# A change to a kernel

A Trainium2 kernel in raw Bass. Each change is traced through the code before it is run; then its result is given, and at the end why.

## The inputs

From the reference program:

~~~python
D_MODEL = 2048
BATCH = 1
SEQ = 256
DEPTH = 1
GRID_W = 64
N_META = 16
EPS = 1e-6
NEG_INF = -1e30
NA_HEADS = 8
NA_HEAD_DIM = 128
NA_WIN_ROWS = 8
NA_WIN_COLS = 16
NA_COL_BLOCK = 16
NA_KEY_COLS = NA_COL_BLOCK + NA_WIN_COLS
MLA_HEADS = 8
MLA_Q_RANK = 512
MLA_KV_RANK = 256
MLA_NOPE_DIM = 128
MLA_ROPE_DIM = 64
MLA_V_DIM = 128
MLA_QK_DIM = MLA_NOPE_DIM + MLA_ROPE_DIM
ROPE_THETA = 10000.0
Q_BLOCK = 128
D_FF = 5632
CONV_W = 3
NA_WIDTH = NA_HEADS * NA_HEAD_DIM
MLA_WIDTH = MLA_HEADS * MLA_V_DIM
D_MIX = NA_WIDTH + MLA_WIDTH
IN_COLS = 3 * NA_WIDTH + MLA_Q_RANK + MLA_KV_RANK + MLA_ROPE_DIM
IN_SPLITS = [NA_WIDTH, 2 * NA_WIDTH, 3 * NA_WIDTH, 3 * NA_WIDTH + MLA_Q_RANK, 3 * NA_WIDTH + MLA_Q_RANK + MLA_KV_RANK]
HEAD_DIM = 128
MOBA_HEADS = 8
MOBA_BLOCK = 256
MOBA_TOPK = 3
MOBA_Q_CHUNK = 32
SB_HEADS = 8
SB_Q_BLOCK = 128
POOL_WINDOWS = (2, 4, 8, 16)
POOL_GROUPS = len(POOL_WINDOWS)
POOL_GROUP = 256
POOL_WIDTH = POOL_GROUP * POOL_GROUPS
N_BRANCH = 3
def setup_inputs(seed=0):
    out = dict(first_inputs(seed))
    for name, value in second_inputs(seed + 1).items():
        if name != "x":
            out[name + "_2"] = value
    return out
def setup_inputs(seed=0):
    import zlib
    import numpy as np
    out = dict(_drawn_inputs(seed))
    spreads = {}
    factors = {'conv_b': 8.0,
     'norm_mix_2': 6.208,
     'norm_ffn_2': 17.829,
     'pool_scale_2': 8.0,
     'norm_final_2': 7.919,
     'rel_bias_2': 4.884}
    for name, (base, spread) in spreads.items():
        noise = np.random.default_rng([zlib.crc32(name.encode()), seed]).standard_normal(out[name].shape)
        drawn = base * np.exp(spread * noise) if base else spread * noise
        out[name] = __import__('jax').numpy.asarray(drawn.astype(out[name].dtype))
    for name, factor in factors.items():
        out[name] = (out[name] * factor).astype(out[name].dtype)
    return out
~~~

## The kernel

This version passes the check below. Parts that the changes do not touch are left out, as marked.

~~~python
from contextlib import ExitStack
import numpy as np
import concourse.bass as bass
from concourse import mybir
F32 = mybir.dt.float32
F32R = mybir.dt.float32r
ACT = mybir.ActivationFunctionType
ALU = mybir.AluOpType
AX_X = mybir.AxisListType.X
P = 128
D = 2048
DB = D // P
META = 16
SEQ = 256
L = META + SEQ
Q0 = META - 2
NQ = L - Q0
QT = 3
QR = NQ // QT
KR = -(-L // 3)
KR2 = L - 2 * KR
LN_EXP = "natural_log_exp_and_others"
HEADS = 8
EPS = 1e-6
NEG = -1e30
FF = 5632
FFB = FF // P
GRID = 64
ROWS = SEQ // GRID
RPR, RPW = 15, 2 * GRID - 1
ROPE = 64
CQB, CKVB = 4, 2
MLA_QK = 192
WINDOWS = (2, 4, 8, 16)
DISTS = 2 * SEQ - 1
COPIES = 32
BUCKETS = 32
GC = 512
CE = 1024
RING = 4
WARM = 7
AHEAD = 2
CD = DB // 2
CF = FFB // 2
CH = HEADS // 2
VEC_SIZES = dict(mix_g=DB, ffn_g=DB, conv_w=3 * FFB, conv_b=FFB, cq_g=CQB, ckv_g=CKVB, na_q_g=1,
                 na_k_g=1, q_nope_g=1, q_rope_g=1, k_nope_g=1, k_rope_g=1, out_g=DB, mix2_g=DB,
                 ffn2_g=DB, final_g=DB, pool_scale=HEADS)
VEC = {name: sum(list(VEC_SIZES.values())[:i]) for i, name in enumerate(VEC_SIZES)}
NVEC = sum(VEC_SIZES.values())
class At:
    def __init__(self, n=0, g=0):
        self.n, self.g = n, g
    def past(self, chunks, groups):
        return At(self.n + chunks, self.g + groups)
class Turn:
    def __init__(self, at, i, chunks, groups):
        assert chunks % RING == 0
        self.first, self.i, self.chunks, self.groups = at, i, chunks, groups
def chunks_behind(at, j=0):
    return at.n + j if isinstance(at, At) else at.i * at.chunks + (at.first.n + j)
def groups_behind(at, per, j=0):
    return at.g * per + j if isinstance(at, At) else at.i * (at.groups * per) + (at.first.g * per + j)
def shifted(at, chunks, groups):
    if isinstance(at, At):
        return at.past(chunks, groups)
    return Turn(at.first.past(chunks, groups), at.i, at.chunks, at.groups)
def slot_of(at, j):
    return (at.n + j if isinstance(at, At) else at.first.n + j) % RING
def loads_of_slot(at, j):
    if isinstance(at, At):
        return (at.n + j) // RING + 1
    return at.i * (at.chunks // RING) + ((at.first.n + j) // RING + 1)
def build(nc, hT, wts, vecs, ident, ones, tril, triu, cos_sin, rp, meta_b, na_mask, relT, onehot,
          neg, inv_count, out):
    NCH = wts.shape[0]
    dist_dram = nc.dram_tensor("distances", (COPIES, HEADS, DISTS + 1), F32, kind="Internal").ap()
    with ExitStack() as ctx:
        def sb(name, shape, dt=F32):
            return ctx.enter_context(nc.sbuf_tensor(name, shape, dt))
        def sem(name):
            return ctx.enter_context(nc.semaphore(name))
        h = sb("h", [P, DB, L])
        xh = sb("xh", [P, DB, L], F32R)
        xl = sb("xl", [P, DB, L], F32R)
        raw = sb("raw", [P, RING, CE])
        whi = sb("whi", [P, RING, CE], F32R)
        wlo = sb("wlo", [P, RING, CE], F32R)
        vec = sb("vec", [P, NVEC])
        ident_s = sb("ident_s", [P, P])
# ... lines 91 to 100 left out
        BIG = 90496
        arena = (nc.sbuf_usable_end - BIG) // 32 * 32
        assert nc.sbuf_base <= arena
        def at(name, offset, shape, dt=F32):
            return nc.alloc_sbuf_tensor_at(name, shape, dt, offset=arena + offset)
# ... lines 106 to 158 left out
        SBN = 3 * P
        sbz = at("sbz", 16384, [P, SBN])
        sbl = at("sbl", 17920, [P, SBN])
        sbs = at("sbs", 19456, [P, SBN])
        sbv = at("sbv", 20992, [P, 2, P])
        sbkv = at("sbkv", 22016, [P, 2, SEQ])
        tril_s = at("tril_s", 24064, [P, P])
        triu_s = sb("triu_s", [P, P])
        invc = sb("invc", [P, 4, META])
        ych = at("ych", 24576, [P, HEADS, SEQ], F32R)
        ycl = at("ycl", 32768, [P, HEADS, SEQ], F32R)
        ybh = at("ybh", 40960, [P, HEADS, SEQ], F32R)
        ybl = at("ybl", 49152, [P, HEADS, SEQ], F32R)
        msum = at("msum", T0, [P, DB, SEQ])
        mh = at("mh", 0, [P, DB, SEQ], F32R)
        ml = at("ml", T0, [P, DB, SEQ], F32R)
        acc = ctx.enter_context(nc.psum_tensor("acc", [P, 4, 512], F32))
        aux = ctx.enter_context(nc.psum_tensor("aux", [P, 4, 512], F32))
        cos_s, sin_s, kpe, kpe_sq = (tab[:, k, :] for k in range(4))
        kpe_g = quad_b[0:ROPE, 3, :]
        raw_landed = [sem(f"raw_landed{s}") for s in range(RING)]
        hi_ready, lo_ready = sem("hi_ready"), sem("lo_ready")
        chunk_used = sem("chunk_used")
        block_done = sem("block_done")
        bank_free = sem("bank_free")
        vec_landed, consts_landed, eps_ready = sem("vec_landed"), sem("consts_landed"), sem("eps_ready")
        h_landed = [sem(f"h_landed{q}") for q in range(4)]
        warm_ready = sem("warm_ready")
        xh_ready = sem("xh_ready")
        sq_ready, sq_used = sem("sq_ready"), sem("sq_used")
        x_ready = sem("x_ready")
        ss_ready, ss_sum, rs_ready = sem("ss_ready"), sem("ss_sum"), sem("rs_ready")
        lat_hi, lat_ready, lat_sum, lat_rs = sem("lat_hi"), sem("lat_ready"), sem("lat_sum"), sem("lat_rs")
        silu_in, silu_out = sem("silu_in"), sem("silu_out")
        act_hi, act_ready = sem("act_hi"), sem("act_ready")
        bias_landed, bias_masked, bias_free = sem("bias_landed"), sem("bias_masked"), sem("bias_free")
        dist_landed, dist_sum, dist_ready, dist_stored = (
            sem("dist_landed"), sem("dist_sum"), sem("dist_ready"), sem("dist_stored"))
        mask_landed, tables_landed = sem("mask_landed"), sem("tables_landed")
        pool_step, pool_ready = sem("pool_step"), sem("pool_ready")
        yb_hi, gate_out = sem("yb_hi"), sem("gate_out")
        m_sum, m_hi, m_ready = sem("m_sum"), sem("m_hi"), sem("m_ready")
        hg_ready, out_ready, stored = sem("hg_ready"), sem("out_ready"), sem("stored")
        STEPS = ("sqn", "sq", "sqa", "vc", "sums", "rs", "qk", "vtp", "vt", "scores", "sx", "exp", "p", "pt", "ptc", "ptd", "pv", "out", "done")
        S = {k: {s: sem(f"{k}_{s}") for s in STEPS} for k in ("na", "mla", "moba")}
        SB = {s: sem(f"sb_{s}") for s in ("copy", "z", "v", "zs", "ln", "sp", "cum", "u", "exp", "a", "pv", "out", "done")}
        class Att:
            def __init__(self, kind, rows, tiles, keys, key_rows, scale, sx, pt, vt, osq, small, ss):
                self.sx, self.pt, self.vt, self.osq, self.small, self.ss = sx, pt, vt, osq, small, ss
                self.kind, self.rows, self.tiles, self.keys, self.scale = kind, rows, tiles, keys, scale
                self.nq = rows * tiles
                self.kt = [(k // key_rows, k, min(key_rows, keys - k)) for k in range(0, keys, key_rows)]
                self.s = S[kind]
        NA = Att("na", QR, QT, L, KR, float(P) ** -0.5, sx_na, pt_na, vt_na, osq_na, small_na, ss_na)
        MLA = Att("mla", QR, QT, L, KR, float(MLA_QK) ** -0.5, sx, pt, vt, osq, small, ss)
        MOBA = Att("moba", P, SEQ // P, SEQ, P, float(P) ** -0.5, sx, pt, vt, osq, small, ss)
        AT_CQ = At()
        AT_CKV = AT_CQ.past(CD, 1)
        AT_QUP = AT_CKV.past(CD, 1)
        AT_KVUP = AT_QUP.past(6, 3)
        AT_QKV = AT_KVUP.past(4, 4)
        AT_OUTB = AT_QKV.past(6 * CD, 6)
        AT_OUTA = AT_OUTB.past(4 * CH, 4)
        AT_FFN = AT_OUTA.past(4 * CH, 4)
        AT_DOWN = AT_FFN.past(11 * 2 * CD, 22)
        AT_IN2 = AT_DOWN.past(4 * CF, 4)
        AT_IN2S = AT_IN2.past(6 * CD, 6)
        AT_MERGEA = AT_IN2S.past(8 * CD, 8)
        AT_POOL = AT_MERGEA.past(4 * (CD + CH), 8)
        AT_MERGE = AT_POOL.past(2, 2)
        AT_OUT2 = AT_MERGE.past(4 * 2 * (CD + CH), 16)
        AT_FFN2 = AT_OUT2.past(4 * CD, 4)
        AT_DOWN2 = AT_FFN2.past(11 * 2 * CD, 22)
        AT_END = AT_DOWN2.past(4 * CF, 4)
        assert nc.sbuf_base <= arena
        assert AT_END.n + RING == NCH
        NCONST = 3 * 16
        NA_DMAS = 7
        MOBA_LOADS = 2 * (P // COPIES) * 16
        def flat(ap):
            return ap.rearrange("p e n -> p (e n)")
        block = ctx.enter_context(nc.Block())
        @block.sync
        def _(sp):
            def load(n, slot):
                sp.dma_start(raw[:, slot, :], wts[bass.ds(n, 1)].rearrange("c p f -> p (c f)"))\
                    .then_inc(raw_landed[slot], 16)
            sp.dma_start(vec[:], vecs).then_inc(vec_landed, 16)
            def load_h(q):
                sp.dma_start(h[:, 4 * q:4 * q + 4, :], hT[:, 4 * q:4 * q + 4, :]).then_inc(h_landed[q], 16)
            load_h(0)
            load(0, 0)
            sp.wait_ge(h_landed[0], 16)
            load(1, 1)
            load_h(1)
            load(2, 2)
            sp.wait_ge(h_landed[1], 16)
            load_h(2)
            load(3, 3)
            load_h(3)
            for dst, src in ((ones_s[:], ones), (ident_s[:], ident), (tab[:, 0:2, :], cos_sin)):
                sp.dma_start(dst, src).then_inc(consts_landed, 16)
            with sp.Fori(1, NCH // RING) as i:
                for s in range(RING):
                    sp.wait_ge(lo_ready, i * RING + (s + 1 - RING))
                    load(i * RING + s, s)
            for q in range(4):
                sp.wait_ge(out_ready, q + 1)
                sp.dma_start(out[:, 4 * q:4 * q + 4, :], h[:, 4 * q:4 * q + 4, META:L]).then_inc(stored, 16)
            sp.wait_ge(stored, 64)
        @block.gpsimd
        def _(pool):
            pool.dma_start(onehot_s[:], onehot).then_inc(dist_landed, 16)
            pool.dma_start(neg_s[:], neg).then_inc(dist_landed, 16)
            pool.dma_start(relT_s[:], relT).then_inc(dist_landed, 16)
            pool.dma_start(triu_s[:], triu).then_inc(tables_landed, 16)
            pool.dma_start(invc[:], inv_count).then_inc(tables_landed, 16)
            pool.wait_ge(dist_ready, 1)
            pool.dma_start(dist_dram.rearrange("c h d -> h c d"), dist.unsqueeze(1).to_broadcast([HEADS, COPIES, DISTS + 1]))\
                .then_inc(dist_stored, 16)
            pool.wait_ge(chunk_used, AT_QKV.n)
            pool.dma_start(mask_s[0:QR], na_mask).then_inc(mask_landed, 16)
            pool.memset(bias[:], 0.0).then_inc(bias_free, 1)
            pool.wait_ge(mask_landed, 16)
            with pool.Fori(0, HEADS) as i:
                pool.wait_ge(bias_free, i + 1)
                pool.dma_start(bias[0:QR, :, 0:META], bass.AP(meta_b.tensor, i * META, [[0, QR], [0, 3], [1, META]]))\
# ... lines 286 to 299 left out
            pool.wait_ge(chunk_used, AT_IN2.n + 1)
            with pool.Fori(0, HEADS) as i:
                pool.wait_ge(bias_free, i + (HEADS + 1))
                for t in range(2):
# ... lines 304 to 312 left out
            def then(ins):
                steps[0] += 1
                ins.then_inc(pool_step, 1)
                pool.wait_ge(pool_step, steps[0])
            for g, w in enumerate(WINDOWS):
# ... lines 318 to 324 left out
                then(pool.tensor_tensor(src[:, :, 0:META], src[:, :, 0:META],
                                        invc[:, g, :].unsqueeze(1).to_broadcast([P, 2, META]), ALU.mult))
                then(pool.tensor_scalar(src[:, :, META:SEQ], src[:, :, META:SEQ], 1.0 / w, None, ALU.mult))
                then(pool.tensor_tensor(src, src, u, ALU.subtract))
                then(pool.tensor_copy(ph[:, 2 * g:2 * g + 2, :], src))
# ... lines 330 to 333 left out
        def _(act):
            def high_part(at, j):
                j += AHEAD
                act.wait_ge(raw_landed[slot_of(at, j)], loads_of_slot(at, j) * 16)
                if not (isinstance(at, At) and at.n + j < RING):
                    act.wait_ge(chunk_used, chunks_behind(at, j - RING + 1))
                act.activation(whi[:, slot_of(at, j), :], raw[:, slot_of(at, j), :], ACT.Copy).then_inc(hi_ready, 1)
            def high_parts(at, count, first=0):
                for j in range(first, count):
                    high_part(at, j)
            def inv_rms(dst, src, n_features, wait, wait_n, done):
                act.wait_ge(wait, wait_n)
                act.activation(dst, src, ACT.Ln, scale=1.0 / n_features, bias=eps_s[:, 0:1])
                act.drain()
                act.activation(dst, dst, ACT.Exp, scale=-0.5).then_inc(done, 1)
            def residual(at, b0, gain, cols, dst_cols, chunks, first=0, ahead=False):
                high_parts(at, chunks, first)
                if ahead:
                    high_part(shifted(at, chunks, 1), 0)
                for ob in range(4):
                    act.wait_ge(bank_free, groups_behind(at, 4, 4 + ob + 1))
                    if gain is not None:
                        act.activation(xh[:, bass.ds(b0 + ob, 1), dst_cols], h[:, bass.ds(b0 + ob, 1), cols],
                                       ACT.Copy, scale=vec[:, bass.ds(b0 + (VEC[gain] + ob), 1)])\
                            .then_inc(xh_ready, 1)
                n = cols.stop - cols.start
                act.activation(quad_b[:, :, 0:n], h[:, bass.ds(b0, 4), cols], ACT.Square).then_inc(sq_ready, 1)
            def exponentials(a, hd):
                act.wait_ge(a.s["sx"], hd + 1)
                src, scale = (aux, a.scale) if a is MLA else (a.sx, 1.0)
                for t in range(a.tiles):
                    last = act.activation(a.sx[0:a.rows, t, 0:a.keys], src[0:a.rows, t, 0:a.keys], ACT.Exp,
                                          bias=a.small[0:a.rows, 0, t:t + 1], scale=scale,
                                          accum_out=a.small[0:a.rows, 1, t:t + 1])
                last.then_inc(a.s["exp"], 1)
            def copy_transposed(a, hd):
                act.wait_ge(a.s["pt"], hd + 1)
                r = a.kt[0][2]
                act.activation(a.pt[0:r, 0:2, 0:a.nq], aux[0:r, 0:2, 0:a.nq], ACT.Copy).then_inc(a.s["ptc"], 1)
            def copy_values_transposed(a):
                act.activation(flat(a.vt[0:KR, 0:2, :]), aux[0:KR, 3, 0:2 * P], ACT.Copy)
                act.activation(a.vt[0:KR2, 2, :], aux[0:KR2, 3, 2 * P:3 * P], ACT.Copy).then_inc(a.s["vt"], 1)
            def outputs(a, hd, dst, gain):
                act.wait_ge(a.s["pv"], hd + 1)
                act.activation(flat(dst[:, bass.ds(hd, 1), 0:NQ]), aux[:, 3, 0:NQ], ACT.Copy,
                               scale=vec[:, bass.ds(hd + gain, 1)])
                act.activation(a.osq[:], aux[:, 3, 0:NQ], ACT.Square).then_inc(a.s["out"], 1)
            def mla_squares(hd):
                act.activation(sq2[:, 0, :], flat(qnope[:, bass.ds(hd, 1), :]), ACT.Square)
                act.activation(sq2[:, 1, :], flat(knope[:, bass.ds(hd, 1), :]), ACT.Square).then_inc(MLA.s["sqn"], 1)
                act.activation(vc[:], flat(vmla[:, bass.ds(hd, 1), :]), ACT.Copy)
            def mla_rope_squares(hd):
                act.activation(sqr[:], flat(qrope[:, bass.ds(hd, 1), :]), ACT.Square)
                act.activation(qg[:], flat(qrope[:, bass.ds(hd, 1), :]), ACT.Copy,
                               scale=vec[0:ROPE, VEC["q_rope_g"]:VEC["q_rope_g"] + 1]).then_inc(MLA.s["sq"], 1)
            def na_squares(hd):
                act.wait_ge(bank_free, 4 + 4 * (AT_QKV.g + 3 * (hd // 4) + 2))
                act.activation(sq2_na[:], qkv[:, 0:2 * HEADS, :].rearrange("p (s e) n -> p s e n", e=HEADS)
                               [:, :, hd, :], ACT.Square).then_inc(NA.s["sq"], 1)
            def na_values(hd):
                act.wait_ge(bank_free, 4 + 4 * (AT_QKV.g + 3 * (hd // 4) + 3))
                act.activation(vc_na[:], qkv[:, 2 * HEADS + hd, :], ACT.Copy).then_inc(NA.s["vc"], 1)
            act.preload_act_table_set(LN_EXP)
            act.wait_ge(vec_landed, 16)
            act.wait_ge(eps_ready, 1)
            for q in range(4):
                act.wait_ge(h_landed[q], 16)
                for b in range(4 * q, 4 * q + 4):
                    act.activation(xh[:, b, :], h[:, b, :], ACT.Copy, scale=vec[:, VEC["mix_g"] + b:VEC["mix_g"] + b + 1])\
                        .then_inc(xh_ready, 1)
                if q == 0:
                    high_part(At(-AHEAD, 0), 0)
                    high_part(At(-AHEAD, 0), 1)
                else:
                    high_part(AT_CQ, 2 * q - 1)
                    act.wait_ge(sq_used, q)
                act.activation(quad_b[:, :, :], h[:, 4 * q:4 * q + 4, :], ACT.Square).then_inc(sq_ready, 1)
                high_part(AT_CQ, 2 * q)
            high_part(AT_CQ, CD - 1)
            inv_rms(rstd[:], aux[:, 3, 0:L], D, ss_sum, 1, rs_ready)
            def latent(at, k0, blocks, gain, c0):
                act.wait_ge(bank_free, groups_behind(at, 4, 4 + 4))
                for k in range(blocks):
                    act.activation(lath[:, k0 + k, c0:L], quad_a[:, k, c0:L], ACT.Copy,
                                   scale=vec[:, gain + k:gain + k + 1])
                return act.activation(quad_b[:, 0:blocks, c0:L], quad_a[:, 0:blocks, c0:L], ACT.Square)
            high_parts(AT_CKV, 2)
            latent(AT_CQ, 0, CQB, VEC["cq_g"], Q0).then_inc(lat_hi, 1)
            high_parts(AT_CKV, 4, 2)
            inv_rms(rs_a[:, Q0:L], aux[:, 3, Q0:L], CQB * P, lat_sum, 1, lat_rs)
            for j in range(4, CD):
                high_part(AT_CKV, j)
            latent(AT_CKV, CQB, CKVB, VEC["ckv_g"], 0)
            act.activation(kpe_g, kpe, ACT.Copy, scale=vec[0:ROPE, VEC["k_rope_g"]:VEC["k_rope_g"] + 1])
            act.activation(kpe_sq, kpe, ACT.Square).then_inc(lat_hi, 1)
            for g in range(3):
# ... lines 430 to 436 left out
            for j in range(6 * CD):
                hd, step = j // 6, j % 6
                na = hd - 4
                if step == 0:
# ... lines 441 to 443 left out
                    if na >= 0:
                        inv_rms(sq2_na[:], aux[:, 0:2, 0:L], P, NA.s["sums"], na + 1, NA.s["rs"])
                    high_part(AT_QKV, j)
                    if na >= 0:
                        na_values(na)
                elif step == 1:
                    inv_rms(sq2[:], aux[:, 0:2, 0:L], MLA_QK, MLA.s["sums"], hd + 1, MLA.s["rs"])
                    copy_values_transposed(MLA)
                    high_part(AT_QKV, j)
                elif step == 2:
                    high_part(AT_QKV, j)
                    if na >= 0:
                        act.wait_ge(NA.s["vtp"], na + 1)
                        copy_values_transposed(NA)
                        exponentials(NA, na)
                elif step == 3:
                    high_part(AT_QKV, j)
                    exponentials(MLA, hd)
                elif step == 4:
                    if na >= 0:
                        copy_transposed(NA, na)
                    high_part(AT_QKV, j)
                    if na >= -1:
                        na_squares(na + 1)
                else:
                    if na >= 0:
                        outputs(NA, na, mixah, VEC["out_g"])
                    copy_transposed(MLA, hd)
                    high_part(AT_QKV, j)
                    if hd + 1 < HEADS:
                        mla_squares(hd + 1)
            for hd in range(4, HEADS):
# ... lines 476 to 480 left out
                inv_rms(sq2_na[:], aux[:, 0:2, 0:L], P, NA.s["sums"], hd + 1, NA.s["rs"])
                high_part(at, 0)
                na_values(hd)
                high_part(at, 1)
                exponentials(NA, hd)
                if hd == 4:
                    inv_rms(rs_b[:, 0:NQ], aux[:, 3, Q0:L], HEADS * P, ss_sum, 2, rs_ready)
                high_part(at, 2)
                if hd + 1 < HEADS:
                    na_squares(hd + 1)
                act.wait_ge(NA.s["vtp"], hd + 1)
                copy_values_transposed(NA)
                copy_transposed(NA, hd)
                high_part(at, 3)
            outputs(NA, HEADS - 1, mixah, VEC["out_g"])
            high_parts(AT_OUTA, 2)
            inv_rms(rs_a[:, 0:NQ], aux[:, 3, Q0:L], HEADS * P, ss_sum, 3, rs_ready)
            residual(AT_OUTA, 0, "ffn_g", slice(Q0, L), slice(Q0, L), CH, 2, True)
            with act.Fori(1, 4) as i:
                residual(Turn(AT_OUTA, i, CH, 1), i * 4, "ffn_g", slice(Q0, L), slice(Q0, L), CH, 1, True)
            def norm_in_first_group(at, k, done=0):
                high_parts(at, CD - 1, done)
                inv_rms(rstd[:], aux[:, 3, 0:L], D, ss_sum, k, rs_ready)
                high_part(at, CD - 1)
            def ffn(start, turn0, k, before_silu):
                def turn(at, i, first):
                    norm_in_first_group(at, k, 1) if first else high_parts(at, CD)
                    high_parts(shifted(at, CD, 1), before_silu)
                    act.wait_ge(silu_in, i + (turn0 + 1))
                    act.activation(quad_b[:, :, 0:SEQ], quad_b[:, :, 0:SEQ], ACT.Silu).then_inc(silu_out, 1)
                    high_parts(shifted(at, CD, 1), CD, before_silu)
                    act.wait_ge(bank_free, groups_behind(at, 4, 4 + 8))
                    act.activation(acth[:, bass.ds(i * 4, 4), :], quad_a[:, :, 0:SEQ], ACT.Copy).then_inc(act_hi, 1)
                turn(start, 0, True)
                with act.Fori(1, 11) as i:
                    turn(Turn(start, i, 2 * CD, 2), i, False)
            ffn(AT_FFN, 0, 4, 3)
# ... lines 518 to 543 left out
            def gate(at):
                act.wait_ge(bank_free, groups_behind(at, 4, 4 + 4))
                act.activation(quad_a[:, :, 0:SEQ], quad_a[:, :, 0:SEQ], ACT.Sigmoid).then_inc(gate_out, 1)
# ... lines 547 to 601 left out
            def times_final_g(b):
                act.activation(h[:, b, META:L], h[:, b, META:L], ACT.Copy,
                               scale=vec[:, VEC["final_g"] + b:VEC["final_g"] + b + 1]).then_inc(hg_ready, 1)
# ... lines 605 to 619 left out
        def _(dve):
            def low_part(at, j):
                j += AHEAD
                dve.wait_ge(hi_ready, chunks_behind(at, j + 1))
                dve.tensor_tensor(wlo[:, slot_of(at, j), :], raw[:, slot_of(at, j), :],
                                  whi[:, slot_of(at, j), :].bitcast(F32), ALU.subtract).then_inc(lo_ready, 1)
            def low_parts(at, count, first=0):
                for j in range(first, count):
                    low_part(at, j)
            def wait_block(at, chunks, ob):
                if ob < 3:
                    dve.wait_ge(block_done, groups_behind(at, 3, ob + 1))
                else:
                    dve.wait_ge(chunk_used, chunks_behind(at, chunks))
            def times_rms(at, chunks, dst, cols, scale=None, rows=P):
                scale = rstd if scale is None else scale
                n = cols.stop - cols.start
                for ob in range(4):
                    wait_block(at, chunks, ob)
                    dve.tensor_tensor(dst(ob), acc[0:rows, ob, 0:n], scale[0:rows, cols], ALU.mult)\
                        .then_inc(bank_free, 1)
            def add_squares(n):
                for ob in range(4):
                    if ob:
                        dve.drain()
                    last = dve.tensor_tensor(ss[:, L - n:L], ss[:, L - n:L], quad_b[:, ob, 0:n], ALU.add)
                return last
            def residual(at, b0, chunks, gain, cols, dst_cols, xh0, sq0, scale=None, first=0, ahead=False):
                low_parts(at, chunks, first)
                n = cols.stop - cols.start
                for ob in range(4):
                    wait_block(at, chunks, ob)
                    src = acc[:, ob, 0:n]
                    if scale is not None:
                        dve.tensor_tensor(quad_a[:, ob, 0:n], src, scale[:, 0:n], ALU.mult)
                        dve.drain()
# ... lines 656 to 658 left out
                if ahead:
                    low_part(shifted(at, chunks, 1), 0)
                if sq0 is None:
                    return
                for ob in range(4):
                    if gain is None:
                        break
                    dve.wait_ge(xh_ready, xh0(ob + 1))
# ... lines 667 to 672 left out
            def scaled_scores(a, hd, bias=None, bias_ready=None):
                R, T, K = a.rows, a.tiles, a.keys
                dve.wait_ge(a.s["scores"], hd + 1)
                if bias is None:
                    dve.tensor_reduce(a.small[0:R, 3, 0:T], aux[0:R, 0:T, 0:K], AX_X, ALU.max, negate=True)
                    dve.drain()
                    dve.tensor_scalar(a.small[0:R, 0, 0:T], a.small[0:R, 3, 0:T], a.scale, None, ALU.mult)\
                        .then_inc(a.s["sx"], 1)
                    return
# ... lines 682 to 687 left out
            def probabilities(a, hd):
                R, T, K = a.rows, a.tiles, a.keys
                dve.wait_ge(a.s["exp"], hd + 1)
                dve.reciprocal(a.small[0:R, 2, 0:T], a.small[0:R, 1, 0:T])
                dve.drain()
                for t in range(T):
                    last = dve.tensor_scalar(a.sx[0:R, t, 0:K], a.sx[0:R, t, 0:K], a.small[0:R, 2, t:t + 1], None,
                                             ALU.mult)
                last.then_inc(a.s["p"], 1)
            def copy_transposed(a, hd):
                dve.wait_ge(a.s["pt"], hd + 1)
                dve.tensor_copy(a.pt[0:KR2, 2, 0:a.nq], aux[0:KR2, 2, 0:a.nq]).then_inc(a.s["ptd"], 1)
            def outputs(a, hd, hi, lo, gain):
                dve.wait_ge(a.s["out"], hd + 1)
                dve.scalar_tensor_tensor(flat(lo[:, bass.ds(hd, 1), 0:NQ]), aux[:, 3, 0:NQ], vec[:, bass.ds(hd + gain, 1)],
                                         flat(hi[:, bass.ds(hd, 1), 0:NQ]).bitcast(F32), ALU.mult, ALU.subtract)
                dve.tensor_tensor(a.ss[:, Q0:L], a.ss[:, Q0:L], a.osq[:], ALU.add).then_inc(a.s["done"], 1)
            def rotated(dst, src):
                dve.drain()
                dve.tensor_tensor(dst[0:ROPE // 2], src[ROPE // 2:ROPE], sin_s[ROPE // 2:ROPE], ALU.mult)
                dve.tensor_tensor(dst[ROPE // 2:ROPE], src[0:ROPE // 2], sin_s[0:ROPE // 2], ALU.mult)
                dve.drain()
                dve.tensor_tensor(src, src, cos_s, ALU.mult)
                dve.drain()
                dve.tensor_tensor(dst, dst, src, ALU.add)
            def add_key_rope_squares(hd):
                dve.wait_ge(MLA.s["sqn"], hd + 1)
                dve.tensor_tensor(sq2[0:ROPE, 1, :], sq2[0:ROPE, 1, :], kpe_sq, ALU.add)
            def add_query_rope_squares(hd):
                dve.wait_ge(MLA.s["sq"], hd + 1)
                dve.tensor_tensor(sq2[0:ROPE, 0, :], sq2[0:ROPE, 0, :], sqr[:], ALU.add).then_inc(MLA.s["sqa"], 1)
            def mla_normed(hd):
                dve.wait_ge(MLA.s["rs"], hd + 1)
                dve.scalar_tensor_tensor(qn[:, 0:NQ], flat(qnope[:, bass.ds(hd, 1), Q0:L]),
                                         vec[:, VEC["q_nope_g"]:VEC["q_nope_g"] + 1], sq2[:, 0, Q0:L],
                                         ALU.mult, ALU.mult)
                dve.scalar_tensor_tensor(kn[:], flat(knope[:, bass.ds(hd, 1), :]),
                                         vec[:, VEC["k_nope_g"]:VEC["k_nope_g"] + 1], sq2[:, 1, :],
                                         ALU.mult, ALU.mult)
                dve.tensor_tensor(kr[:], kpe, sq2[0:ROPE, 1, :], ALU.mult)
                dve.drain()
                dve.tensor_tensor(qr[:, 0:NQ], sqr[:, Q0:L], sq2[0:ROPE, 0, Q0:L], ALU.mult)\
                    .then_inc(MLA.s["qk"], 1)
            def na_normed(hd):
                dve.wait_ge(NA.s["rs"], hd + 1)
                dve.scalar_tensor_tensor(qn_na[:, 0:NQ], qkv[:, hd, Q0:L],
                                         vec[:, VEC["na_q_g"]:VEC["na_q_g"] + 1], sq2_na[:, 0, Q0:L], ALU.mult, ALU.mult)
                dve.scalar_tensor_tensor(kn_na[:], qkv[:, HEADS + hd, :],
                                         vec[:, VEC["na_k_g"]:VEC["na_k_g"] + 1], sq2_na[:, 1, :], ALU.mult, ALU.mult)\
                    .then_inc(NA.s["qk"], 1)
            dve.memset(vc[:], 0.0).then_inc(warm_ready, 1)
            dve.memset(eps_s[:], EPS)
            dve.memset(ss[:], 0.0)
            for q in (qnope[:, :, 0:Q0], qrope[:, :, 0:Q0], qkv[:, 0:HEADS, 0:Q0]):
                dve.memset(q, 0.0)
            dve.drain()
            dve.sem_inc(bank_free, 4)
            dve.sem_inc(eps_ready, 1)
            for a in (MLA, NA, MOBA):
                dve.sem_inc(a.s["done"], 1)
            dve.wait_ge(vec_landed, 16)
            for q in range(4):
                for b in range(4 * q, 4 * q + 4):
                    dve.wait_ge(xh_ready, b + 1)
                    last = dve.scalar_tensor_tensor(xl[:, b, :], h[:, b, :],
                                                    vec[:, VEC["mix_g"] + b:VEC["mix_g"] + b + 1],
                                                    xh[:, b, :].bitcast(F32), ALU.mult, ALU.subtract)
                    if b % 2:
                        last.then_inc(x_ready, 1)
                if q == 0:
                    low_part(At(-AHEAD, 0), 0)
                    low_part(At(-AHEAD, 0), 1)
                else:
                    low_part(AT_CQ, 2 * q - 1)
                dve.wait_ge(sq_ready, q + 1)
                add_squares(L).then_inc(sq_used, 1)
                low_part(AT_CQ, 2 * q)
            low_part(AT_CQ, CD - 1)
            dve.wait_ge(rs_ready, 1)
            times_rms(AT_CQ, CD, lambda ob: quad_a[:, ob, Q0:L], slice(Q0, L))
            dve.memset(ss[:], 0.0)
            low_parts(AT_CKV, 2)
            dve.wait_ge(lat_hi, 1)
            for k in range(CQB):
                last = dve.scalar_tensor_tensor(latl[:, k, Q0:L], quad_a[:, k, Q0:L],
                                                vec[:, VEC["cq_g"] + k:VEC["cq_g"] + k + 1],
                                                lath[:, k, Q0:L].bitcast(F32), ALU.mult, ALU.subtract)
            last.then_inc(lat_ready, 1)
            low_parts(AT_CKV, CD, 2)
            for k in range(CKVB):
                wait_block(AT_CKV, CD, k)
                dve.tensor_tensor(quad_a[:, k, :], acc[:, k, 0:L], rstd[:], ALU.mult).then_inc(bank_free, 1)
            wait_block(AT_CKV, CD, 3)
            dve.tensor_tensor(kpe, acc[0:ROPE, 2, 0:L], rstd[0:ROPE, :], ALU.mult).then_inc(bank_free, 2)
            dve.wait_ge(lat_hi, 2)
# ... lines 783 to 811 left out
            for j in range(6 * CD):
                hd, step = j // 6, j % 6
                na = hd - 4
                def evict_group():
                    if j % CD == CD - 1:
                        half, part = divmod(j // CD, 3)
                        c0 = 0 if part else Q0
                        times_rms(AT_QKV.past(j - CD + 1, j // CD), CD,
                                  lambda ob: qkv[:, part * HEADS + 4 * half + ob, c0:L], slice(c0, L))
                if step == 0:
# ... lines 822 to 824 left out
                    add_query_rope_squares(hd)
                    low_part(AT_QKV, j)
                    if na >= 0:
                        na_normed(na)
                elif step == 1:
                    rotated(sqr[:], qg[:])
                    low_part(AT_QKV, j)
                    evict_group()
                    mla_normed(hd)
                elif step == 2:
                    if na == 0:
                        dve.wait_ge(dist_stored, 16)
                    if na >= 0:
                        scaled_scores(NA, na, bias, (bias_masked, na + 1))
                    low_part(AT_QKV, j)
                elif step == 3:
                    if na >= 0:
                        probabilities(NA, na)
                    scaled_scores(MLA, hd)
                    low_part(AT_QKV, j)
                    evict_group()
                elif step == 4:
                    if na >= 0:
                        copy_transposed(NA, na)
                    probabilities(MLA, hd)
                    low_part(AT_QKV, j)
                else:
                    copy_transposed(MLA, hd)
                    if na >= 0:
                        outputs(NA, na, mixah, mixal, VEC["out_g"])
                    low_part(AT_QKV, j)
                    evict_group()
            for hd in range(4, HEADS):
# ... lines 858 to 864 left out
                na_normed(hd)
                low_part(at, 0)
                scaled_scores(NA, hd, bias, (bias_masked, hd + 1))
                low_part(at, 1)
# ... lines 869 to 961 left out
            def gates(at):
                times_rms(at, CD, lambda ob: quad_a[:, ob, 0:SEQ], slice(META, L))
            def branch(at, i, gate_n, dst):
                dve.wait_ge(gate_out, gate_n)
                for ob in range(4):
                    wait_block(at, CH, ob)
                    dve.tensor_tensor(dst(ob), acc[:, ob, 0:SEQ], quad_a[:, ob, 0:SEQ], ALU.mult).then_inc(bank_free, 1)
            dve.wait_ge(tables_landed, 48)
            with dve.Fori(0, 4) as i:
                start = Turn(AT_MERGEA, i, CD + CH, 2)
                for j in range(CD + CH):
# ... lines 973 to 978 left out
                    if step == 0:
                        dve.wait_ge(SB["z"], hd + 1)
                        dve.tensor_scalar(sbz[:], aux[:, 0, 0:SBN], float(P) ** -0.5, None, ALU.mult).then_inc(SB["zs"], 1)
                    elif step == 1:
                        dve.wait_ge(SB["ln"], hd + 1)
                        dve.scalar_tensor_tensor(sbs[:], sbz[:], 0.0, sbl[:], ALU.max, ALU.add)
                        dve.drain()
                        for c in (0, 2 * P):
                            last = dve.tensor_tensor(sbs[:, c:c + P], sbs[:, c:c + P], triu_s[:], ALU.mult)
                        last.then_inc(SB["sp"], 1)
                        dve.scalar_tensor_tensor(sbz[:], sbz[:], 0.0, sbl[:], ALU.min, ALU.subtract)
                        dve.drain()
# ... lines 991 to 1040 left out
        def _(pe):
            def chunk(at, j, chunks, x_hi, x_lo, n, blocks=4, width=P, row=GC, per_chunk=2, halfway=None):
                slot = slot_of(at, j)
                pe.wait_ge(lo_ready, chunks_behind(at, j + 1))
                for ob in range(blocks):
                    if halfway and ob == 2:
# ... lines 1047 to 1061 left out
            def group(at, chunks, *args, waits={}, **kwargs):
                for j in range(chunks):
                    if j in waits:
                        pe.wait_ge(*waits[j])
                    chunk(at, j, chunks, *args, **kwargs)
            def token_sums(wait, n_wait, of=ss):
                pe.wait_ge(wait, n_wait)
                pe.matmul(aux[:, 3, 0:L], ones_s[:], of[:], start=True, stop=True).then_inc(ss_sum, 1)
            def norm_in_first_group(at, x_hi, x_lo, n, x0):
                for j in range(CD):
                    if j % 2 == 0:
                        pe.wait_ge(x_ready, x0 + j // 2 + 1)
                    chunk(at, j, CD, x_hi, x_lo, n)
                    if j == CD - 3:
                        token_sums(x_ready, x0 + 4)
            def transpose_probabilities(a, hd):
                pe.wait_ge(a.s["p"], hd + 1)
                for t in range(a.tiles):
                    for kt, k, nk in a.kt:
                        last = pe.transpose(aux[0:nk, kt, t * a.rows:(t + 1) * a.rows], a.sx[0:a.rows, t, k:k + nk],
                                            ident_s[0:a.rows, 0:a.rows])
                last.then_inc(a.s["pt"], 1)
            def weigh_values(a, hd):
                pe.wait_ge(a.s["ptc"], hd + 1)
                if len(a.kt) > 2:
                    pe.wait_ge(a.s["ptd"], hd + 1)
                for kt, k, nk in a.kt:
                    last = pe.matmul(aux[:, 3, 0:a.nq], a.vt[0:nk, kt, :], a.pt[0:nk, kt, 0:a.nq], start=kt == 0,
                                     stop=kt == len(a.kt) - 1)
                last.then_inc(a.s["pv"], 1)
            def transpose_values(src, tiles):
                for kt, k, nk in tiles:
                    last = pe.transpose(aux[0:nk, 3, kt * P:kt * P + P], src[:, k:k + nk], ident_s[:])
                return last
            def x1(t):
                return lambda kt: t[:, kt, :]
            def x2(t):
                return lambda kt: t[:, kt, 0:SEQ]
            def xq(t):
                return lambda kt: t[:, kt, 0:NQ]
            def xtail(t):
                return lambda kt: t[:, kt, Q0:L]
            def first_chunk(x_hi, x_lo, n):
                pe.wait_ge(hi_ready, 1)
                for ob in range(4):
                    pe.wait_ge(bank_free, ob + 1)
                    for t in range(2):
                        c = t * GC + ob * P
                        pe.matmul(acc[:, ob, 0:n], whi[:, 0, c:c + P], x_hi(t), start=t == 0, stop=False)
                        pe.matmul(acc[:, ob, 0:n], whi[:, 0, c:c + P], x_lo(t), start=False, stop=False)
                pe.wait_ge(lo_ready, 1)
                for ob in range(4):
                    for t in range(2):
# ... lines 1115 to 1151 left out
            def mla_sums(hd):
                pe.wait_ge(MLA.s["sqa"], hd + 1)
                pe.wait_ge(MLA.s["done"], hd + 1)
                for k in range(2):
                    pe.matmul(aux[:, k, 0:L], ones_s[:], sq2[:, k, :], start=True, stop=True)
                transpose_values(vc, MLA.kt).then_inc(MLA.s["sums"], 1)
            def mla_scores(hd):
                pe.wait_ge(MLA.s["qk"], hd + 1)
                for t in range(QT):
                    pe.matmul(aux[0:QR, t, 0:L], qn[:, t * QR:(t + 1) * QR], kn[:], start=True, stop=False)
                for t in range(QT):
                    last = pe.matmul(aux[0:QR, t, 0:L], qr[:, t * QR:(t + 1) * QR], kr[:], start=False, stop=True)
                last.then_inc(MLA.s["scores"], 1)
            def na_sums(hd):
                pe.wait_ge(NA.s["sq"], hd + 1)
                for s in range(2):
                    last = pe.matmul(aux[:, s, 0:L], ones_s[:], sq2_na[:, s, :], start=True, stop=True)
                last.then_inc(NA.s["sums"], 1)
            def na_scores(hd):
                pe.wait_ge(NA.s["qk"], hd + 1)
                for t in range(QT):
                    last = pe.matmul(aux[0:QR, t, 0:L], qn_na[:, t * QR:(t + 1) * QR], kn_na[:], start=True, stop=True)
                last.then_inc(NA.s["scores"], 1)
            def na_values(hd):
                pe.wait_ge(NA.s["vc"], hd + 1)
                pe.wait_ge(NA.s["done"], hd + 1)
                transpose_values(vc_na, NA.kt).then_inc(NA.s["vtp"], 1)
# ... lines 1179 to 1213 left out
                def finish_head():
                    weigh_values(NA, hd)
                    if hd + 1 < HEADS:
                        na_sums(hd + 1)
# ... lines 1218 to 1235 left out
            def ffn(start, c0, c1, n, x0):
                def turn(at, first):
                    xs = (lambda kt: xh[:, kt, c0:c0 + n], lambda kt: xl[:, kt, c0:c0 + n], n)
                    norm_in_first_group(at, *xs, x0) if first else group(at, CD, *xs)
                    group(shifted(at, CD, 1), CD, lambda kt: xh[:, kt, c1:c1 + SEQ], lambda kt: xl[:, kt, c1:c1 + SEQ],
                          SEQ)
                turn(start, True)
                with pe.Fori(1, 11) as i:
                    turn(Turn(start, i, 2 * CD, 2), False)
            def down(start, a0):
                for k in range(4):
                    group(start.past(k * CF, k), CF, x1(acth), x1(actl), SEQ,
                          waits={0: (act_ready, a0 + 10), CF - 2: (act_ready, a0 + 11)} if k == 0 else {})
# ... lines 1249 to 1269 left out
            with pe.Fori(0, 4) as i:
                start = Turn(AT_MERGEA, i, CD + CH, 2)
                for j in range(CD + CH):
# ... lines 1273 to 1286 left out
                    elif step == 3:
                        pe.wait_ge(SB["sp"], hd + 1)
                        pe.matmul(aux[:, 2, 0:SEQ], tril_s[:], sbs[:, 0:SEQ], start=True, stop=False)
                        pe.matmul(aux[:, 2, P:SEQ], ones_s[:], sbs[:, SEQ:SBN], start=False, stop=True)
# ... lines 1291 to 1299 left out
            for g in range(2):
                at = AT_POOL.past(g, g)
                slot = slot_of(at, 0)
                pe.wait_ge(lo_ready, at.n + 1)
                for ob in range(4):
                    pe.wait_ge(bank_free, 4 * at.g + ob + 1)
# ... lines 1306 to 1331 left out
def _blocks(a, n):
    return np.ascontiguousarray(np.asarray(a).reshape(n, P).T)
def _chunks(w, c0, c1, rows=2, width=GC):
    part = w[:, c0:c1]
    if c1 - c0 < width:
        part = np.concatenate([part, np.zeros((w.shape[0], width - (c1 - c0)), w.dtype)], axis=1)
    n = w.shape[0] // (rows * P)
    return part.reshape(n, rows, P, width).transpose(0, 2, 1, 3).reshape(n, P, rows * width)
def _layout(inputs):
# ... lines 1341 to 1343 left out
    stream = []
    def groups(w, lo=0, hi=None):
        for c in range(lo, w.shape[1] if hi is None else hi, GC):
            stream.append(_chunks(w, c, c + GC))
# ... lines 1348 to 1387 left out
    def column(a, n=P):
        c = np.zeros((P, 1), np.float32)
        c[:n, 0] = a
        return c
# ... lines 1392 to 1404 left out
    hT = tokens.T.reshape(DB, P, L).transpose(1, 0, 2)
# ... lines 1406 to 1410 left out
    return dict(hT=hT, wts=wts, vecs=vecs, rp=rp, meta_b=f["na_meta_bias"][0], relT=f["rel_bias_2"].T, **_constants())
def _constants():
# ... lines 1413 to 1422 left out
    mask[2:, META:] = np.where(np.tile(seen, (ROWS, ROWS)), 0.0, NEG)
# ... lines 1424 to 1433 left out
    count = np.minimum(np.arange(META)[None] + 1, np.array(WINDOWS)[:, None]).astype(f4)
# ... lines 1435 to 1438 left out
_ARGS = ("hT", "wts", "vecs", "ident", "ones", "tril", "triu", "cos_sin", "rp", "meta_b", "na_mask", "relT",
         "onehot", "neg", "inv_count")
def kernel(**inputs):
# ... lines 1442 to 1446 left out
    for name in _ARGS:
        a = np.ascontiguousarray(given[name])
        arrays[f"in_{name}"] = a
        args.append(nc.dram_tensor(f"in_{name}", a.shape, F32, kind="ExternalInput").ap())
    out = nc.dram_tensor("out_T", (P, DB, SEQ), F32, kind="ExternalOutput").ap()
# ... lines 1452 to 1456 left out
~~~

## The check

Each version is built for the chip and then run in the instruction-level simulator with its race detector on. The run must end, and the outputs must be finite and agree with the reference within bounds. A version can fail by a data race, a semaphore race, a deadlock, NaN or inf, wrong values, a read of memory that it has not written, or a refusal by the build. The simulator fills memory that was never written with NaN and refuses most reads of bytes that still belong to an earlier tile.

## Change 1, to the kernel above

~~~diff
--- before.py
+++ after.py
@@ -182,6 +182,7 @@
         block_done = sem("block_done")
         bank_free = sem("bank_free")
         vec_landed, consts_landed, eps_ready = sem("vec_landed"), sem("consts_landed"), sem("eps_ready")
+        h_half_landed = sem("h_half_landed")
         h_landed = [sem(f"h_landed{q}") for q in range(4)]
         warm_ready = sem("warm_ready")
         xh_ready = sem("xh_ready")
@@ -244,21 +245,33 @@
                 sp.dma_start(raw[:, slot, :], wts[bass.ds(n, 1)].rearrange("c p f -> p (c f)"))\
                     .then_inc(raw_landed[slot], 16)
             sp.dma_start(vec[:], vecs).then_inc(vec_landed, 16)
-            def load_h(q):
-                sp.dma_start(h[:, 4 * q:4 * q + 4, :], hT[:, 4 * q:4 * q + 4, :]).then_inc(h_landed[q], 16)
-            load_h(0)
+            def load_h(q, first=0, count=4, landed=None):
+                b = 4 * q + first
+                sp.dma_start(h[:, b:b + count, :], hT[:, b:b + count, :]).then_inc(landed or h_landed[q], 16)
+            load_h(0, 0, 2)
             load(0, 0)
+            load_h(0, 2, 2, h_half_landed)
             sp.wait_ge(h_landed[0], 16)
             load(1, 1)
             load_h(1)
+            sp.wait_ge(raw_landed[0], 16)
             load(2, 2)
+            load(3, 3)
             sp.wait_ge(h_landed[1], 16)
             load_h(2)
-            load(3, 3)
+            sp.wait_ge(lo_ready, 1)
+            load(4, 0)
+            sp.wait_ge(h_landed[2], 16)
             load_h(3)
+            sp.wait_ge(lo_ready, 2)
+            load(5, 1)
+            sp.wait_ge(lo_ready, 3)
+            load(6, 2)
             for dst, src in ((ones_s[:], ones), (ident_s[:], ident), (tab[:, 0:2, :], cos_sin)):
                 sp.dma_start(dst, src).then_inc(consts_landed, 16)
-            with sp.Fori(1, NCH // RING) as i:
+            sp.wait_ge(lo_ready, 4)
+            load(7, 3)
+            with sp.Fori(2, NCH // RING) as i:
                 for s in range(RING):
                     sp.wait_ge(lo_ready, i * RING + (s + 1 - RING))
                     load(i * RING + s, s)
@@ -399,10 +412,12 @@
             for q in range(4):
                 act.wait_ge(h_landed[q], 16)
                 for b in range(4 * q, 4 * q + 4):
+                    if b == 2:
+                        high_part(At(-AHEAD, 0), 0)
+                        act.wait_ge(h_half_landed, 16)
                     act.activation(xh[:, b, :], h[:, b, :], ACT.Copy, scale=vec[:, VEC["mix_g"] + b:VEC["mix_g"] + b + 1])\
                         .then_inc(xh_ready, 1)
                 if q == 0:
-                    high_part(At(-AHEAD, 0), 0)
                     high_part(At(-AHEAD, 0), 1)
                 else:
                     high_part(AT_CQ, 2 * q - 1)
@@ -754,8 +769,9 @@
                                                     xh[:, b, :].bitcast(F32), ALU.mult, ALU.subtract)
                     if b % 2:
                         last.then_inc(x_ready, 1)
+                    if b == 1:
+                        low_part(At(-AHEAD, 0), 0)
                 if q == 0:
-                    low_part(At(-AHEAD, 0), 0)
                     low_part(At(-AHEAD, 0), 1)
                 else:
                     low_part(AT_CQ, 2 * q - 1)
~~~

### Trace

1. The diff by hunk.
   - Semaphores: one new name, `h_half_landed`.
   - sync: `h` blocks 0-1 and 2-3 become two DMAs. Chunks 4 to 7 leave the loop and are issued by hand into slots 0 to 3. The three constant loads move behind `lo_ready` 3. The loop starts at 2.
   - act: the high part of chunk 0 moves between blocks 1 and 2 of `xh`, with a wait on `h_half_landed`.
   - dve: the low part of chunk 0 moves between blocks 1 and 2 of `xl`.

2. Semaphore. `h_half_landed` gets one DMA increment of 16 and one wait at 16. The printed names come to roughly 120 with the three sets of 19 STEPS and the 13 of SB, against 256 on the core. No space concern arises.

3. Who reads `h[:, 2:4, :]`, which `h_landed[0]` no longer covers? The first act reads are the copies at b = 2 and 3. They follow `act.wait_ge(h_half_landed, 16)`, placed before the copy at b == 2. The Square over `h[:, 0:4, :]` comes later on act, behind that same wait. dve reads `h[:, 2]` after `dve.wait_ge(xh_ready, b + 1)`, with value 3, which the copy at b = 2 supplies; that copy followed the half's landing. For blocks 0 and 1, `h_landed[0]` >= 16 is the full count of one DMA. With `b = 4 * q + first`, the calls give ranges 0:2, 2:4, 4:8, 8:12 and 12:16, so all 16 blocks are loaded once. The default `landed=None` selects `h_landed[q]` for the others.

4. The DMAs on sync may finish in any order. Does the half DMA's lateness hurt anything? It writes bytes disjoint from blocks 0-1 and from every other load. Its own semaphore means a neighbour's increments cannot fill its count. The Trainium skill's DMA page says an increment of 16 means all data landed only at the full count, and warns of two flights sharing one semaphore; that sharing does not occur here.

5. Raw slots by hand. Does `load(4, 0)` overwrite chunk 0 too early? It waits `lo_ready` 1. The first `low_part(At(-AHEAD, 0), 0)` gives j = 2, slot (-2+2)%4 = 0, and waits `hi_ready` >= -2+3 = 1. So dve's increment follows act's read and its own read of raw slot 0. `load(5, 1)` waits 2, `load(6, 2)` waits 3, `load(7, 3)` waits 4: each is the low part of the chunk leaving that slot. In the loop, i = 2, s = 0 waits 8+0+1-4 = 5 and loads chunk 8 into slot 0, whose prior chunk 4 is the fifth low part. At i = 2, s = 3 the wait is 8 and chunk 11 replaces 7. For i = 10, s = 1, the wait is 38 and chunk 41 replaces 37. The last trip i = NCH//4 - 1 is unchanged. Chunks 4 to 7 appear exactly once.

6. Shared count on `raw_landed[slot]`. Could loads 0 and 4 be in flight together on `raw_landed[0]`? `lo_ready` 1 implies `hi_ready` 1, and act's high part of chunk 0 waits `raw_landed[0]` >= 16. The second DMA starts only after the first is complete. The same chain holds for slots 1 to 3. sync's added wait on `raw_landed[0]` at 16 comes before its `load(4, 0)`, so only load 0 can meet it.

7. Order of the counters. act emits high parts 0, 1, 2, 3, ... : chunk 0 at b == 2, chunk 1 after block 3, chunk 2 as `high_part(AT_CQ, 0)`. dve emits low parts 0 after b == 1, 1 after b == 3, 2 after the squares. `b == 1` and `b == 2` occur only at q = 0, so nothing is repeated. The removed lines are each replaced once.

8. Does the earlier `hi_ready` 1 expose the PE to `xh` or `xl`? `first_chunk` waits `hi_ready` 1 and the banks, then reads `x_hi(t)` and `x_lo(t)` for t = 0, 1. Formerly `hi_ready` 1 implied `xh` blocks 0 to 3; now it implies blocks 0 and 1, exactly the two read. `xl` was never covered by `hi_ready`, since dve writes it; its cover is an `x_ready` wait at the call, which is left out. The increment `x_ready` 1 still sits on the dve write of block 1, which follows `xh_ready` 2. The call itself is not shown, yet neither the increment's meaning nor its value changed.

9. `lo_ready` 1 formerly implied `xl` blocks 0 to 3, and now implies 0 and 1. Chunk 0 uses only t = 0 and 1. Chunk 1, blocks 2 and 3, waits `lo_ready` 2, and dve raises that after block 3, as before. So a hidden dependence of chunk 1 on that counter keeps its cover.

10. Deadlock, start. sync issues vec, h 0-1, chunk 0, h 2-3, then waits `h_landed[0]`: a plain DMA. It waits `h_landed[1]` after `load_h(1)` and `raw_landed[0]` after `load(0, 0)`. At `lo_ready` 1: act needs `h_landed[0]`, chunk 0 and the eps and vec signals; dve needs `xh_ready` 2 and `hi_ready` 1. Every DMA needed is already issued. act then waits the half, also issued.

11. Deadlock, middle. `lo_ready` 2 needs chunk 1, issued. `lo_ready` 3 needs chunk 2, the Square and `sq_ready` 1; `high_part(AT_CQ, 0)` has at.n + j = 2 < 4, so no `chunk_used` wait. Thus the constants are issued without any PE progress. `lo_ready` 4 needs h blocks 4-7 and chunk 3, both issued; n + j = 3 < 4, again no PE wait. Chunk 7 is issued next.

12. Deadlock, later. The high part of chunk 4 waits `raw_landed[0]` >= 32 (load 4, already possible) and `chunk_used` >= 1. Even if the PE awaited the constants before its first chunk, step 11 shows them issued before this point is needed. `load_h(3)` follows `h_landed[2]` and precedes the wait on `lo_ready` 2, so act at q = 3 finds it. From i = 2 the waits run as before.

13. Could the delayed constants reach a consumer too late? Their three increments and full count of 48 are the same, and the printed openings of act and dve do not wait on them ahead of `lo_ready` 3. The readers' waits are on unprinted lines; the destinations and counts did not change, so any guard on them keeps its meaning.

14. Weighing. No fault is found in the slots, counts or waits. The riskiest new access is `load(4, 0)` over raw slot 0, closed by `sp.wait_ge(lo_ready, 1)` and dve's own wait on `hi_ready`. Next is the PE's earlier read of `xh` blocks 0-1, covered by act's order before chunk 0's high part and by `x_ready`. The remaining doubt lies in the left-out opening of the PE. The forecast is a pass.

Verdict before the run: it passes the check (chance of passing: 90 in 100).

### Result

The version passed the check. It also gave the right result on a Trainium2 chip.

## Why change 1 passed

A near version failed with a semaphore race:

~~~text
SemaphoreRace: SP (I-115) waits for semaphore $112 h_landed0 >= 16, which can be met by SP (I-111) (incremented it to 16) and also by SP (I-113) (incremented it to 32): on hardware the wait may pass after either.
~~~

From that version to this one:

~~~diff
--- before.py
+++ after.py
@@ -183,4 +183,5 @@
         bank_free = sem("bank_free")
         vec_landed, consts_landed, eps_ready = sem("vec_landed"), sem("consts_landed"), sem("eps_ready")
+        h_half_landed = sem("h_half_landed")
         h_landed = [sem(f"h_landed{q}") for q in range(4)]
         warm_ready = sem("warm_ready")
@@ -245,10 +246,10 @@
                     .then_inc(raw_landed[slot], 16)
             sp.dma_start(vec[:], vecs).then_inc(vec_landed, 16)
-            def load_h(q, first=0, count=4):
+            def load_h(q, first=0, count=4, landed=None):
                 b = 4 * q + first
-                sp.dma_start(h[:, b:b + count, :], hT[:, b:b + count, :]).then_inc(h_landed[q], 16)
+                sp.dma_start(h[:, b:b + count, :], hT[:, b:b + count, :]).then_inc(landed or h_landed[q], 16)
             load_h(0, 0, 2)
             load(0, 0)
-            load_h(0, 2, 2)
+            load_h(0, 2, 2, h_half_landed)
             sp.wait_ge(h_landed[0], 16)
             load(1, 1)
@@ -414,5 +415,5 @@
                     if b == 2:
                         high_part(At(-AHEAD, 0), 0)
-                        act.wait_ge(h_landed[0], 32)
+                        act.wait_ge(h_half_landed, 16)
                     act.activation(xh[:, b, :], h[:, b, :], ACT.Copy, scale=vec[:, VEC["mix_g"] + b:VEC["mix_g"] + b + 1])\
                         .then_inc(xh_ready, 1)
~~~

The easiest place to break was the split of the first `h` load. Two DMAs are now in flight together, and both sync and act wait on `h_landed[0]` at 16.

`load_h(0, 2, 2, h_half_landed)` keeps this right. `h_landed[0]` receives only the 16 of blocks 0-1, and `h_half_landed` only the 16 of blocks 2-3. `act.wait_ge(h_half_landed, 16)` stands before the copy at `b == 2`.

The near version sent both halves to `h_landed[q]`. Its message says the wait `h_landed0 >= 16` on SP can be met by I-111 or by I-113. Those are likely `load_h(0, 0, 2)` and `load_h(0, 2, 2)`, with I-115 being `sp.wait_ge(h_landed[0], 16)`.

The checker's rule comes from the message: one wait value must not be reachable by different unordered increments. The Trainium skill's page "DMA: Bandwidth & Descriptors" gives the chip's reason. Engines finish independently, so a count of 16 may mix parts of two DMAs. Act's own wait at 16 in the near version could then let it read blocks 0-1 before they landed (not run).

The reloads of `raw` reuse a semaphore per slot safely. `sp.wait_ge(lo_ready, 1)` before `load(4, 0)` follows act's wait for the full 16 of chunk 0, and slots 1 to 3 follow the same chain.

The trace in hindsight. Steps 3 and 4 decided it: act's wait on the half precedes the first read of block 2, and separate semaphores keep each count of 16 tied to one DMA. Step 4 named the very sharing that the near version's message reports. Steps 5 and 6 closed the slot reloads; the recount agrees, for example 40 + 1 + 1 - 4 = 38 at i = 10, s = 1. Steps 8, 9 and 13 rested partly on left-out lines: the call of `first_chunk`, its `x_ready` cover, and the readers of the constants. The pass settles those doubts for the checker, and the correct chip result agrees for that run.

To carry over. When one DMA is split into two that are in flight together, check that each half has its own semaphore, or that no wait uses a partial count, and that each reader waits for the half it reads.
